# A change to a kernel

A Trainium2 kernel in raw Bass. Each change is traced through the code before it is run; then its result is given, and at the end why.

## The inputs

From the reference program:

~~~python
D_MODEL = 2048
BATCH = 1
SEQ = 256
DEPTH = 1
MIX_WIDTH = D_MODEL
DA_WIDTH = MIX_WIDTH // 2
RW_WIDTH = MIX_WIDTH - DA_WIDTH
DA_HEADS = 8
DA_V_DIM = DA_WIDTH // DA_HEADS
DA_QK_DIM = DA_V_DIM // 2
RW_HEAD_SIZE = 64
RW_HEADS = RW_WIDTH // RW_HEAD_SIZE
RW_DECAY_LORA = 64
RW_A_LORA = 64
RW_GATE_LORA = 160
IN_COLS = 3 * DA_WIDTH + 3 * RW_WIDTH
Q_BLOCK = 128
N_GROUPS = 4
EXPERTS_PER_GROUP = 8
N_EXPERTS = N_GROUPS * EXPERTS_PER_GROUP
TOP_K_IN_GROUP = 2
D_EXPERT = 512
MOE_BLOCK = 128
NORM_EPS = 1e-6
LN_X_EPS = 64e-5
kernel_name = 'hybrid_diffattn_rwkv7_hmoe'
_drawn_inputs = setup_inputs
def setup_inputs(seed: int = 0) -> dict:
    key = jax.random.key(seed)
    keys = iter(jax.random.split(key, 48))
    def nrm(shape, scale):
        return scale * jax.random.normal(next(keys), shape, jnp.float32)
    def uni(shape, lo, hi):
        return jax.random.uniform(next(keys), shape, jnp.float32, lo, hi)
    L, D = DEPTH, D_MODEL
    return {
        'x': nrm((BATCH, SEQ, D), 1.0),
        'g_mix': 1.0 + nrm((L, D), 0.02),
        'w_in': nrm((L, D, IN_COLS), D ** -0.5),
        'w_out': nrm((L, MIX_WIDTH, D), MIX_WIDTH ** -0.5),
        'da_lambda_q1': nrm((L, DA_QK_DIM), 0.1),
        'da_lambda_k1': nrm((L, DA_QK_DIM), 0.1),
        'da_lambda_q2': nrm((L, DA_QK_DIM), 0.1),
        'da_lambda_k2': nrm((L, DA_QK_DIM), 0.1),
        'da_subln_g': 1.0 + nrm((L, DA_V_DIM), 0.02),
        'rw_mu_x': uni((L, 3, D), 0.0, 1.0),
        'rw_mu_rkv': uni((L, 3, RW_WIDTH), 0.0, 1.0),
        'rw_w0': uni((L, RW_WIDTH), -2.5, 0.5),
        'rw_w1': nrm((L, D, RW_DECAY_LORA), D ** -0.5),
        'rw_w2': nrm((L, RW_DECAY_LORA, RW_WIDTH), 0.3 * RW_DECAY_LORA ** -0.5),
        'rw_a0': nrm((L, RW_WIDTH), 0.1),
        'rw_a1': nrm((L, D, RW_A_LORA), D ** -0.5),
        'rw_a2': nrm((L, RW_A_LORA, RW_WIDTH), 0.5 * RW_A_LORA ** -0.5),
        'rw_g1': nrm((L, D, RW_GATE_LORA), D ** -0.5),
        'rw_g2': nrm((L, RW_GATE_LORA, RW_WIDTH), RW_GATE_LORA ** -0.5),
        'rw_k_k': 0.85 + nrm((L, RW_WIDTH), 0.02),
        'rw_k_a': 1.0 + nrm((L, RW_WIDTH), 0.02),
        'rw_r_k': nrm((L, RW_HEADS, RW_HEAD_SIZE), 0.1),
        'rw_ln_w': 1.0 + nrm((L, RW_WIDTH), 0.02),
        'rw_ln_b': nrm((L, RW_WIDTH), 0.01),
        'g_ffn': 1.0 + nrm((L, D), 0.02),
        'moe_w_group': nrm((L, D, N_GROUPS), D ** -0.5),
        'moe_b_group': nrm((L, N_GROUPS), 0.01),
        'moe_w_expert': nrm((L, D, N_EXPERTS), D ** -0.5),
        'moe_b_expert': nrm((L, N_GROUPS, EXPERTS_PER_GROUP), 0.01),
        'moe_w_gate': nrm((L, N_EXPERTS, D, D_EXPERT), D ** -0.5),
        'moe_w_up': nrm((L, N_EXPERTS, D, D_EXPERT), D ** -0.5),
        'moe_w_down': nrm((L, N_EXPERTS, D_EXPERT, D), D_EXPERT ** -0.5),
        'g_final': 1.0 + nrm((D,), 0.02),
    }
def setup_inputs(seed=0):
    import zlib
    import numpy as np
    out = dict(_drawn_inputs(seed))
    spreads = {}
    factors = {'rw_k_k': 29.907,
     'rw_k_a': 3.26,
     'rw_ln_w': 4.867,
     'rw_ln_b': 17.551,
     'moe_b_group': 24.093,
     'moe_b_expert': 15.145,
     'g_final': 7.539,
     'da_lambda_k1': 4.476,
     'da_lambda_q2': 4.53,
     'da_subln_g': 8.0,
     'g_ffn': 3.457}
    for name, (base, spread) in spreads.items():
        noise = np.random.default_rng([zlib.crc32(name.encode()), seed]).standard_normal(out[name].shape)
        drawn = base * np.exp(spread * noise) if base else spread * noise
        out[name] = __import__('jax').numpy.asarray(drawn.astype(out[name].dtype))
    for name, factor in factors.items():
        out[name] = (out[name] * factor).astype(out[name].dtype)
    return out
~~~

## The kernel

This version passes the check below. Parts that the changes do not touch are left out, as marked.

~~~python
import math
from contextlib import ExitStack
import concourse.bass as bass
from concourse import mybir
ALU = mybir.AluOpType
ACT = mybir.ActivationFunctionType
AX = mybir.AxisListType
F32 = mybir.dt.float32
I32 = mybir.dt.int32
P = 128
S = 256
D = 2048
TT = S // P
L = 64
NC = S // L
KT = D // P
CW = 512
MW = D // 2
MT = MW // P
QC = 3 * MW // MT
KQ = KT // 4
NE, NG, EG = 32, 4, 8
DE = 512
B = 32
# ... lines 25 to 32 left out
        self.eng, self.sem, self.start, self.base, self.n = eng, sem, 0, 0, 0
# ... lines 34 to 46 left out
def bcast(ap, n):
    return ap.unsqueeze(2).broadcast_to([ap.shape[0], ap.shape[1], n])
def hybrid_layer(nc, x, g_mix, w_in, w_out, da_lambda_q1, da_lambda_k1, da_lambda_q2, da_lambda_k2, da_subln_g,
# ... lines 50 to 52 left out
    with ExitStack() as ctx:
        def sb(name, shape, dt=F32):
            return ctx.enter_context(nc.sbuf_tensor(name, shape, dt))
        def sem(name):
            return ctx.enter_context(nc.semaphore(name))
        ps = ctx.enter_context(nc.psum_tensor("ps", [P, 8, CW], F32))
        ring = sb("ring", [P, MSLOTS * MSLOT])
        res = sb("res", [P, TT, D])
        xT = sb("xT", [P, KT, S])[:, :, :]
        oT = sb("oT", [P, KT, S])[:, :, :]
        wk = sb("wk", [P, 5376])
        ident = sb("ident", [P, P])
        same16 = sb("same16", [P, P])
        same32 = sb("same32", [P, P])
        same64 = sb("same64", [P, P])
        cross64 = sb("cross64", [P, P])
        causal = sb("causal", [P, 2, P])
        mask2 = sb("mask2", [P, 2, L])
        again = sb("again", [P, S])
        ones = sb("ones", [P, P])
        fold32 = sb("fold32", [P, 32])
        foldr = sb("foldr", [P, P])
# ... lines 75 to 80 stand in the diff
                n *= k
            v = ring[:, off:off + n]
            if len(shape) == 2:
# ... lines 84 to 124 left out
        before = otok.rearrange("p a b -> p (a b)")[:, MW:MW + 4 * S].rearrange("p (a b) -> p a b", a=4)
# ... lines 126 to 134 left out
        for par in range(2):
            amats[par], q = work(q, NC, 4, L)
        ARin, q = work(q, NC, 2, L)
        for par in range(2):
# ... lines 139 to 145 left out
        for par in range(2):
# ... lines 147 to 168 left out
        for par in range(2):
# ... lines 170 to 179 left out
        for par in range(2):
# ... lines 181 to 202 left out
        s_free = sem("early_slots_read")
# ... lines 204 to 272 left out
        s_uov = sem("out_block_added")
# ... lines 274 to 280 left out
        s_le = sem("lambda_exps_ready")
        s_out = sem("outputs_written")
# ... lines 283 to 289 stand in the diff
                n *= k
            v = oTf[:, off:off + n]
# ... lines 292 to 297 left out
        G4 = P // B
        xe, q = place(0, 2, KT, B)
        xg, q = place(q, CW)
        partg, q = place(q, DE)
        silu, q = place(q, FT, B)
        hT, q = place(q, FT, B)
        pick, q = place(q, TT, P)
        pickg, q = place(q, TT, P)
# ... lines 306 to 312 stand in the diff
        br, q0 = work(q0, NG + NE)
        assert q0 == 5376
        lg, q = work(q, TT, NG + NE)
        lm, q = work(q, TT, NG)
        ohg, q = work(q, TT, NG)
# ... lines 318 to 338 left out
        scratch = cmp_.rearrange("p a b -> p (a b)")[:, 0:CW]
        cmp_ = cmp_[:, 0:UNITS, :]
        xtr, q = work(q, 2, 4, P)
        ssb, q = work(q, TT, D // CW)
# ... lines 343 to 346 left out
        shifted, q = work(q, TT)
        unit_i, q = work(q, UNITS + 1)
# ... lines 349 to 362 stand in the diff
        m_lm = sem("group_logits_shifted")
        m_le = sem("group_exps_ready")
# ... lines 365 to 387 left out
        m_xt2 = sem("tokens_turned")
        m_xe = sem("tokens_feature_major")
# ... lines 390 to 398 left out
        m_add = sem("scattered_added")
# ... lines 400 to 410 left out
        NB = NE // G4
# ... lines 412 to 416 left out
        HD = D // 2
        grows = Gs[0:8, :]
        gfin = mslot(1, FT, D)[:, 0, :]
        lastsq = mslot(1, FT, D)[:, 1, :]
        hg = mslot(1, FT, D)[:, 2:2 + TT, :]
        USLOTS = (0, 2, 3)
        QW = HD // G4
        w_in_t = w_in.rearrange("a (k p) n -> p (a k) n", p=P)
        w_out_t = w_out.rearrange("a (k p) n -> p (a k) n", p=P)
        RW0 = 3 * MW
# ... lines 427 to 432 stand in the diff
        HALVES = (4, 6, 7, 9, 10, 12, 13, 14)
        xn = oT.rearrange("p k s -> p (k s)").rearrange("p (t d) -> p t d", t=TT)
        def load_rows(eng, dst, group):
            at = 0
            for v, n in group:
                if len(v.shape) == 3:
                    v = v.rearrange("a b c -> a (b c)")
                eng.dma_start(dst[at:at + n, :], v.rearrange("a (k p) -> (a k) p", p=P)).then_inc(s_rows, 16)
                at += n
        block = ctx.enter_context(nc.Block())
        @block.sync
        def _(sp):
            def load_rkv(n, first=False):
                for kq in range(4):
                    if not first:
                        sp.wait_ge(s_free, n * 4 + (kq - 3))
                    sp.dma_start(eslot[kq].rearrange("p (k n) -> p k n", k=KQ),
                                 w_in_t[:, kq * KQ:(kq + 1) * KQ, bass.ds(n * CW + RW0, CW)]).then_inc(s_ring[kq], 16)
            for t in range(TT):
                sp.dma_start(res[:, t, :], x[0, t * P:(t + 1) * P, :]).then_inc(s_x[t], 16)
            load_rows(sp, rows_b, ((rw_k_k, MT), (rw_k_a, MT), (rw_r_k, MT), (rw_ln_w, MT), (rw_ln_b, MT), (da_subln_g, 1)))
            load_rkv(0, first=True)
            for dst, w in ((w1s, rw_w1), (a1s, rw_a1), (g1s, rw_g1)):
                sp.dma_start(dst, w.rearrange("a (k p) n -> p (a k) n", p=P)).then_inc(s_lora1, 16)
# ... lines 457 to 465 left out
            with sp.Fori(0, MT) as p:
                for kq in range(4):
                    sp.wait_ge(s_free, p * 4 + (4 * RB + kq - 3))
                    sp.dma_start(eslot[kq][:, 0:KQ * QC].rearrange("p (k n) -> p k n", k=KQ),
                                 w_in_t[:, kq * KQ:(kq + 1) * KQ, bass.ds(p * QC, QC)]).then_inc(s_ring[kq], 16)
            def load_out(half, blocks, slots):
                for s in slots:
                    j = blocks[s // 2]
                    sp.wait_ge(s_free, WO + 8 * (1 - half) + 4 * (j // 2) + s - 3)
                    sp.dma_start(eslot[s].rearrange("p (k n) -> p k n", k=4),
                                 w_out_t[:, half * MT + 4 * (s % 2):half * MT + 4 * (s % 2) + 4,
                                         j * CW:(j + 1) * CW]).then_inc(s_ring[s], 16)
# ... lines 478 to 493 stand in the diff
            sp.wait_ge(s_rw, MT)
            def first_chunks(a, b):
                for n in range(a, b):
                    load_chunk((n + LEAD) % MSLOTS, slice(n // CHUNKS, n // CHUNKS + 1), n % CHUNKS,
# ... lines 498 to 503 left out
            sp.wait_ge(s_free, WO + 16)
# ... lines 505 to 521 left out
            for n in range(MSLOTS + 7 * 4 * CHUNKS, NE * CHUNKS):
# ... lines 523 to 528 left out
                for fs, cols, done in ((slice(0, FT), slice(0, HD), m_last[0]), (slice(0, 2), slice(HD, D), m_last[1]),
                                       (slice(2, FT), slice(HD, D), m_ring[s])):
                    sp.dma_start(mslot(s, FT, D)[:, fs, cols], rows_in[:, fs, cols]).then_inc(done, 16)
# ... lines 532 to 542 left out
            for n in range(2 * TT):
                t = n // 2
                if n % 2 == 0:
                    sp.wait_ge(m_fo, t + 1)
                    cols = slice(HD, D)
                else:
                    sp.wait_ge(m_fa, t + 1)
                    cols = slice(0, HD)
                sp.dma_start(out[0, t * P:(t + 1) * P, cols], hg[:, t, cols]).then_inc(s_out, 16)
            sp.wait_ge(s_out, 16 * 2 * TT)
        @block.gpsimd
        def _(pool):
# ... lines 555 to 576 left out
            g.tensor_tensor(fold32[:, :], ident[:, 0:32], ident[:, 32:64], ALU.add).then_inc(s_mask, 1)
# ... lines 578 to 619 left out
            def shift_bonus(n):
                pool.wait_ge(r_bn, n + 1)
                at = projR[:, 2 * MT + n, :]
                g.tensor_scalar(at, at, col(V_LNB + n), None, ALU.add).then_inc(s_bg, 1)
# ... lines 624 to 644 left out
                                     base=P, pattern=[[-1, 2 * P]], channel_multiplier=1))
            assert own.n == DIST_STEPS
            pool.wait_ge(s_on, TT)
# ... lines 648 to 656 stand in the diff
                g.tensor_tensor(hg[:, t, 0:HD], res[:, t, 0:HD], gfin[:, 0:HD], ALU.mult).then_inc(m_hp, 1)
        @block.tensor
        def _(pe):
            mm = pe.matmul
            pe.wait_ge(s_mask, 3)
            def turn(k, t):
                return pe.transpose(ps[:, k // 2, (k % 2) * S + t * P:(k % 2) * S + (t + 1) * P],
                                    xn[:, t, k * P:(k + 1) * P], ident[:, :])
            for k in range(KT - 2):
# ... lines 666 to 670 left out
            pe.transpose(vec_ps[:, NA_ROWS:NA_ROWS + NB_ROWS], rows_b[0:NB_ROWS, :],
                         ident[0:NB_ROWS, 0:NB_ROWS]).then_inc(s_vecT, 1)
# ... lines 673 to 691 left out
            def rkv_block(n, fold=False, outs=False):
                for kq in range(4):
# ... lines 694 to 711 left out
                    last.then_inc(s_free, 1)
# ... lines 713 to 721 left out
            pe.wait_ge(s_mix, KT * 2)
# ... lines 723 to 728 left out
            pe.wait_ge(s_mix, KT * 3)
# ... lines 730 to 771 left out
            def bonus(q, par, bank, at):
                pe.wait_ge(r_am, q * 4 + 4)
                mm(ps[:, bank, at:at + S], same64[:, :], rkrs[par], start=True, stop=True).then_inc(r_bo, 1)
# ... lines 775 to 870 left out
            def project(p, par, steps):
                for i in steps:
# ... lines 873 to 887 left out
                    if half == 1:
                        if c == 2:
                            last.then_inc(s_free, 1)
# ... lines 891 to 893 left out
            for i in range(16):
# ... lines 895 to 915 left out
                if c == 3:
                    last.then_inc(s_free, 1)
# ... lines 918 to 920 left out
            def group_variance(m, bank, at):
                pe.wait_ge(s_csq, m + 1)
                mm(ps[:, bank, at:at + S], same64[:, :], projR[:, m, :], start=True, stop=True).then_inc(s_var, 1)
            def pair(p, par):
                q, qar = p + 1, 1 - par
                at = 0
# ... lines 927 to 956 left out
            def out_tile(jbase, jj, t, half, uses, parts=(0, 1)):
                for u in parts:
# ... lines 959 to 965 left out
                    if t == 1:
                        last.then_inc(s_free, 1)
                if t == 0 and parts[-1] == 1:
                    last.then_inc(s_uo, 1)
            def rwkv_half(n, part):
                if n < 2:
                    pe.wait_ge(s_rw, (MT // 2, MT)[part])
                if part == 0:
                    pe.wait_ge(s_uov, n + 1)
# ... lines 975 to 1031 left out
            for m in range(MT):
                for t in range(TT):
                    last = pe.transpose(ps[:, m // 2, (m % 2) * S + t * P:(m % 2) * S + (t + 1) * P],
                                        otok[:, t * MT + m, :], ident[:, :])
                if m % 2:
                    last.then_inc(s_ot, 1)
# ... lines 1038 to 1047 stand in the diff
                if n == 0:
                    pe.wait_ge(m_wr, 2)
                for c in range(4):
                    k = n // 2 * 4 + c
                    last = mm(ps[:, 6 + n % 2, 0:NG + NE], xtr[:, n % 2, c, :], wr[:, k, :], start=(k == 0),
                              stop=(k == KT - 1))
                if n == HB - 1:
                    last.then_inc(m_lg, 1)
            for n in range(HB + 2):
                if n < HB:
                    pe.wait_ge(s_uov, MT + n + 1)
# ... lines 1059 to 1064 left out
            for _ in range(10):
                mm(ps[:, 0, 0:S], ident[:, :], flat, start=True, stop=True)
# ... lines 1067 to 1071 left out
            mm(ps[:, 1, 0:NE], ones[:, :], mk[:, 0, :], start=True, stop=False)
            mm(ps[:, 1, 0:NE], ones[:, :], mk[:, 1, :], start=False, stop=True).then_inc(m_ps, 1)
            def gather(n, b, u, picks=2):
# ... lines 1075 to 1082 stand in the diff
                pe.wait_ge(m_xg, n + 1)
                for c in range(CW // P):
                    last = pe.transpose(ps[:, 0, c * P:(c + 1) * P], xg[:, c * P:(c + 1) * P], ident[:, :])
                last.then_inc(m_xt2, 1)
            def turn_picks(b, cols=slice(0, P)):
                pe.wait_ge(m_sg, b * 8 + 8)
                pe.wait_ge(m_add, b * 8 + 4)
                for t in range(TT):
                    last = pe.transpose(ps[cols, 4, t * P:(t + 1) * P], pickg[:, t, cols], ident[:, :])
                last.then_inc(m_gt, 1)
            def gate_up(s, par, j, kqs=range(4)):
                w = mslot(s, KT, DE)
# ... lines 1095 to 1116 left out
            def scatter(b, t, rows=slice(0, P), cs=range(G4)):
                for c in cs:
                    pe.wait_ge(m_add, b * 8 + (4 * t + c + 1))
                    mm(ps[:, 4 + c, :], pickT[rows, t, :], yo[rows, c, :], start=True, stop=True).then_inc(m_sc, 1)
            def spread_gain():
                pe.wait_ge(m_gf, 16)
                pe.wait_ge(m_gtc, NB)
                pe.wait_ge(m_add, 8 * (NB - 1) + 4)
# ... lines 1125 to 1141 left out
            def last_expert(landed):
                n, i, par = NE - 1, NB - 1, 1
                pe.wait_ge(m_gf, 18)
                pe.wait_ge(m_gtc, NB)
# ... lines 1146 to 1149 left out
                pe.wait_ge(m_xe, n + 1)
# ... lines 1151 to 1172 left out
                pe.wait_ge(m_add, 8 * NB + 4)
# ... lines 1174 to 1182 left out
            def expert(i, u, last_one, spread=False):
                n = i * 4 + u
                par, nxt = u % 2, (u + 1) % 2
                def landed(j):
                    c = CHUNKS * u + j
                    s = (c + LEAD) % MSLOTS
                    pe.wait_ge(m_ring[s], i * (16 * CYC) + 16 * (c // MSLOTS + 1))
                    return s
                if last_one:
                    last_expert(landed)
                    return
                if u == 1:
                    pe.wait_ge(m_fifth, 16)
                gate_up(landed(1), par, 1).then_inc(m_read, 1)
                gather(n + 1, (i + 1) if u == 3 else i, (u + 1) % 4)
                if u == 1:
                    turn_picks(i)
                fold(n)
                turn_tokens(n + 1)
                pe.wait_ge(m_h, n + 1)
                down(landed(2)).then_inc(m_read, 1)
                if spread:
                    spread_gain()
                pe.wait_ge(m_xe, n + 2)
                gate_up(landed(CHUNKS), nxt, 0).then_inc(m_read, 1)
                if u == 3:
                    pe.wait_ge(m_gtc, i + 1)
                    pe.wait_ge(m_ya, n + 2)
                    pe.wait_ge(m_yv, n + 2)
                    for t in range(TT):
                        scatter(i, t)
            gather(0, 0, 0)
            turn_tokens(0)
            pe.wait_ge(m_xe, 1)
# ... lines 1217 to 1227 left out
            with pe.If(units > 0):
                pe.wait_ge(m_hg, 4)
                with pe.Fori(0, UNITS) as u:
                    with pe.If(units > u):
# ... lines 1232 to 1236 left out
                        pe.wait_ge(m_xe, n + 1)
# ... lines 1238 to 1240 left out
                        pe.wait_ge(m_gtc, u + (NB + 1))
# ... lines 1242 to 1249 left out
        def _(act):
# ... lines 1251 to 1258 left out
            for t in range(TT):
# ... lines 1260 to 1263 left out
                a.activation(rs[:, t:t + 1], ss[:, t:t + 1], ACT.Sqrt, bias=ssv[:, TT + t:TT + t + 1],
                             scale=1.0 / D).then_inc(s_std, 1)
            act.dma_start(lamrow[:, 0, :], da_lambda_q1.broadcast_to([P, 64])).then_inc(s_lam, 16)
            act.dma_start(lamrow[:, 1, :], da_lambda_k1.broadcast_to([P, 64])).then_inc(s_lam, 16)
            act.dma_start(lamrow[:, 2, :], da_lambda_q2.broadcast_to([P, 64])).then_inc(s_lam, 16)
            act.dma_start(lamrow[:, 3, :], da_lambda_k2.broadcast_to([P, 64])).then_inc(s_lam, 16)
# ... lines 1270 to 1275 left out
            def rkv_copies(n):
                for c in range(4):
                    if c < 3:
                        act.wait_ge(s_pr, n * 3 + c + 1)
                    else:
                        act.wait_ge(s_free, n * 4 + 4)
                    a.copy(projR[:, one(n * 4 + c), :], ps[:, c, 0:S]).then_inc(s_prA, 1)
# ... lines 1283 to 1288 left out
            a.copy(tta[64:128, :], ps[64:128, 4, 0:S]).then_inc(s_la, 1)
# ... lines 1290 to 1293 left out
            a.copy(tgp, ps[:, 6, 0:S]).then_inc(s_la, 1)
# ... lines 1295 to 1297 left out
            for half in range(2):
# ... lines 1299 to 1303 left out
                for i in range(4):
                    act.wait_ge(s_l2, 12 * half + (MT + i + 1))
                    a.copy(gate[:, 4 * half + i, :], ps[:, 4 * (1 - half) + i, 0:S]).then_inc(s_l3, 1)
# ... lines 1307 to 1319 left out
            def power(q, n):
                act.wait_ge(r_sq, q * 4 + n + 1)
                a.copy(Wm[second, :, :], ps[second, 2, 0:NC * (L + LB)].rearrange("p (c t) -> p c t", c=NC)[:, :, 0:L]).then_inc(r_sqa, 1)
# ... lines 1323 to 1337 left out
            def last_block_copy(c):
                if c < 3:
                    act.wait_ge(s_pr, (RB - 1) * 3 + c + 1)
                else:
                    act.wait_ge(s_free, 4 * RB)
                a.copy(projR[:, (RB - 1) * 4 + c, :], ps[:, 6 + c % 2, 0:S]).then_inc(s_prA, 1)
# ... lines 1344 to 1362 left out
            def solve_copy(p, par, k):
                c, phase = k // 3, k % 3
                act.wait_ge(r_s, p * 11 + k + 1)
                at = ps[second, 5, phase * L:(phase + 1) * L]
                if phase < 2:
                    a.copy((Rs, SA)[phase][second, :], at).then_inc(r_sw, 1)
                else:
                    a.activation(Hs[(c + 1) % 2][second, :], at, ACT.Copy, scale=hscs[par][second, c:c + 1]).then_inc(r_sw, 1)
            def qkv_copy(p, par, c):
                if c < 2:
                    act.wait_ge(s_pa, p * 2 + c + 1)
                else:
                    act.wait_ge(s_free, p * 4 + (4 * RB + 4))
                a.copy(projA[:, one(p * 3 + c), :], ps[:, 6 + (par + c) % 2, 0:S]).then_inc(s_paA, 1)
            def group_squares(m):
                act.wait_ge(r_yv, m + 2)
                act.wait_ge(r_yw, m + 2)
                a.activation(projR[:, m, :], oT[:, MT + m, :], ACT.Square).then_inc(s_csq, 1)
            def group_std(m):
                act.wait_ge(s_vo, m + 1)
                at = projR[:, MT + m, :]
                a.activation(at, at, ACT.Sqrt).then_inc(s_gsd, 1)
            def pair(p, par, prep=True):
# ... lines 1386 to 1407 left out
                a.copy(oT[second, one(p + MT), :], ps[second, 3, 0:S]).then_inc(r_yw, 1)
                token_k(q, qar)
                qkv_copy(p, par, 2)
            def last_pair(p, par):
# ... lines 1412 to 1420 left out
                a.copy(oT[second, one(p + MT), :], ps[second, 3, 0:S]).then_inc(r_yw, 1)
# ... lines 1422 to 1425 left out
            def head_v(h):
                act.wait_ge(t_vt, h + 1)
                a.copy(vtoks[h % 2].rearrange("p a b -> p (a b)"), ps[:, 6, 0:S]).then_inc(t_vta, 1)
# ... lines 1429 to 1437 left out
            act.sem_inc(s_uov, 2)
# ... lines 1439 to 1443 left out
            for h in range(MT):
                act.wait_ge(t_at, h + 1)
                a.copy(aT.rearrange("p a b -> p (a b)"), ps[:, 6, 0:3 * P]).then_inc(t_ata, 1)
# ... lines 1447 to 1451 left out
                for t in range(TT):
                    act.wait_ge(t_osq, h * 2 + (t + 1))
                    a.activation(osq, otok[:, h + t * MT, :], ACT.Square, accum_out=ssq[:, h + t * MT:h + t * MT + 1]).then_inc(t_osq, 1)
# ... lines 1455 to 1462 left out
            act.sem_inc(m_add, 4)
            act.sem_inc(m_ss, 1)
            act.sem_inc(m_ya, 1)
            act.sem_inc(m_yv, 1)
            for n in range(2 * D // CW):
# ... lines 1468 to 1474 stand in the diff
            act.wait_ge(m_sm, 1)
            a.activation(rs, ss, ACT.Sqrt, bias=eps6, scale=1.0 / D).then_inc(m_sd, 1)
            act.wait_ge(m_lm, 1)
            a.activation(lm, lm, ACT.Exp).then_inc(m_le, 1)
            act.wait_ge(m_de, 1)
            a.activation(m2, m2, ACT.Exp).then_inc(m_ee, 1)
# ... lines 1481 to 1490 stand in the diff
            def gate_sum(n):
                act.wait_ge(m_read, n * CHUNKS + 1)
                a.copy(partg.rearrange("p (f q) -> p f q", f=FT),
                       ps[:, 1, :].rearrange("p (q f) -> p f q", f=FT)).then_inc(m_p, 1)
            def up_sum(n):
                act.wait_ge(m_read, n * CHUNKS + 2)
                a.copy(partu.rearrange("p (f q) -> p f q", f=FT),
# ... lines 1498 to 1505 left out
            def outputs(n, u):
                act.wait_ge(m_read, n * CHUNKS + CHUNKS)
                a.copy(yo[u * B:(u + 1) * B, 0, :], ps[0:B, 3, :])
                a.copy(yo[u * B:(u + 1) * B, 1, :], ps[B:2 * B, 3, :]).then_inc(m_ya, 1)
# ... lines 1510 to 1516 left out
            def last_expert():
                n = NE - 1
                act.wait_ge(m_gf, 17)
                a.copy(gfin, ps[:, 4:8, :].rearrange("p a b -> p (a b)")).then_inc(m_gf, 1)
                gate_sum(n)
                act.wait_ge(m_lp, TT + 1)
                a.copy(pickg.rearrange("p a b -> p (a b)"), ps[:, 0, 0:S]).then_inc(m_lp, 1)
                act.wait_ge(m_sel, n + 1)
                a.activation(silu.rearrange("p f b -> p (f b)"), ps[:, 3, 0:FT * B], ACT.Silu).then_inc(m_sil, 1)
# ... lines 1526 to 1528 left out
                a.copy(yo[:, 0, 0:QW], ps[:, 3, 0:QW]).then_inc(m_lp, 1)
                act.wait_ge(m_read, NE * CHUNKS)
                a.copy(yo[:, 1, 0:QW], ps[:, 2, 0:QW]).then_inc(m_lp, 1)
# ... lines 1532 to 1534 left out
                for t in range(TT):
# ... lines 1536 to 1538 left out
                    a.activation(rs[:, t:t + 1], ssl[:, t, 1:2], ACT.Sqrt, bias=ssv[:, t:t + 1],
                                 scale=1.0 / D).then_inc(m_fd, 1)
            def expert(i, u, last_one):
                if last_one:
                    last_expert()
                    return
                n = i * 4 + u
                sums(n)
                tokens(n + 1)
# ... lines 1548 to 1557 stand in the diff
            act.wait_ge(m_tab, 1)
            units = act.value_load(unit_i[0:1, UNITS:UNITS + 1], min_val=0, max_val=UNITS)
            for u in range(4):
                expert(NB - 1, u, u == 3)
            with act.If(units > 0):
                with act.Fori(0, UNITS) as u:
                    with act.If(units > u):
# ... lines 1565 to 1571 stand in the diff
                    act.sem_inc(m_turn, 1)
                act.wait_ge(m_fin, 1)
                for t in range(TT):
                    act.wait_ge(m_fs, 2 * TT + t)
                    a.activation(lastsq, res[:, t, :], ACT.Square, accum_out=ss[:, t:t + 1]).then_inc(m_fs, 1)
                    act.wait_ge(m_fs, 2 * TT + t + 1)
                    a.activation(rs[:, t:t + 1], ss[:, t:t + 1], ACT.Sqrt, bias=eps6, scale=1.0 / D).then_inc(m_redo, 1)
# ... lines 1579 to 1583 left out
        def _(dve):
# ... lines 1585 to 1587 left out
            for t in range(TT):
# ... lines 1589 to 1593 left out
                v.tensor_scalar(ssv[:, TT + t:TT + t + 1], ssv[:, t:t + 1], 1.0 / D, 1e-6, ALU.mult, ALU.add).then_inc(s_hsq, 1)
# ... lines 1595 to 1597 left out
                for half in (slice(0, D // 2), slice(D // 2, D)):
                    v.tensor_scalar(xn[:, t, half], res[:, t, half], rs2[:, t:t + 1], None, ALU.mult).then_inc(s_xn, 1)
            dve.wait_ge(s_vecT, 1)
            v.tensor_copy(vec[:, 0:NA_ROWS + NB_ROWS], vec_ps).then_inc(s_vec, 1)
# ... lines 1602 to 1668 left out
            def decay_sums(n, first=False):
                lwf = lw.rearrange("p a b -> p (a b)")
                at = slice(n * S, n * S + S) if isinstance(n, int) else bass.ds(n * S, S)
# ... lines 1672 to 1705 left out
            first, second = slice(0, L), slice(L, P)
# ... lines 1707 to 1722 left out
            def bonus(q, bank, at):
# ... lines 1724 to 1726 left out
                v.tensor_tensor(vp, vp, ps[:, bank, at:at + S].unsqueeze(1), ALU.mult).then_inc(r_bn, 1)
# ... lines 1728 to 1798 left out
            def variance(m, bank, at):
                dve.wait_ge(s_var, m + 1)
                v.tensor_scalar(projR[:, MT + m, :], ps[:, bank, at:at + S], 1.0 / L, 64e-5, ALU.mult, ALU.add).then_inc(s_vo, 1)
# ... lines 1802 to 1813 left out
            def solve_copy(p, par, k):
                c, phase = k // 3, k % 3
                dve.wait_ge(r_s, p * 11 + k + 1)
                at = ps[first, 4, phase * L:(phase + 1) * L]
                if phase < 2:
                    v.tensor_copy((Rs, SA)[phase][first, :], at).then_inc(r_sv, 1)
                else:
                    if c == 0:
                        dve.wait_ge(r_h, p + 1)
                    v.tensor_scalar(Hs[(c + 1) % 2][first, :], at, hscs[par][first, c:c + 1], None, ALU.mult).then_inc(r_sv, 1)
            def pair(p, par, prep=True):
# ... lines 1825 to 1863 left out
                v.tensor_copy(oT[first, one(p + MT), :], ps[first, 1, 0:S].unsqueeze(1)).then_inc(r_yv, 1)
                if p + 3 < MT:
                    unit_keys(p + 3)
            def last_pair(p, par):
# ... lines 1868 to 1876 left out
                v.tensor_copy(oT[first, one(p + MT), :], ps[first, 1, 0:S].unsqueeze(1)).then_inc(r_yv, 1)
# ... lines 1878 to 1882 left out
            def add_rwkv_tile(n):
                t, j = n % 2, n // 2
                if t == 0:
# ... lines 1886 to 1893 stand in the diff
                for c in range(2):
                    dve.wait_ge(t_sc, h * 2 + c + 1)
# ... lines 1896 to 1917 left out
            def head_output(h):
                dve.wait_ge(t_o, h + 1)
                v.tensor_copy(otok.rearrange("p (t h) d -> p t h d", t=TT)[:, :, h:h + 1, :],
                              ps[:, 7, 0:S].rearrange("p (t d) -> p t d", t=TT).unsqueeze(2)).then_inc(t_ov, 1)
# ... lines 1922 to 1942 left out
            for t in range(TT):
                ot = otok[:, t * MT:(t + 1) * MT, :]
                v.tensor_tensor(ot, ot, bcast(rst[:, t * MT:(t + 1) * MT], P), ALU.mult).then_inc(s_on, 1)
# ... lines 1946 to 1953 left out
            for n in range(2 * D // CW):
                j, t = n // 2, n % 2
                if t == 0:
# ... lines 1957 to 1968 stand in the diff
            def rows(q, n):
                return q.unsqueeze(2).broadcast_to([P, TT, n])
            def repeat(q, n):
                return q.unsqueeze(1).broadcast_to([P, TT, n])
# ... lines 1973 to 1978 left out
            dve.wait_ge(m_ss, 2 * D // CW + 1)
            v.tensor_reduce(ss, ssb, AX.X, ALU.add).then_inc(m_sm, 1)
            dve.wait_ge(m_sd, 1)
# ... lines 1982 to 1988 stand in the diff
            own.join()
            groups, experts = lg[:, :, 0:NG], lg[:, :, NG:NG + NE]
            first_max(groups, m1, ohg, NG)
            v.tensor_tensor(lm, groups, rows(m1, NG), ALU.subtract).then_inc(m_lm, 1)
            op(v.tensor_scalar(eqs[:, :, 0:NG], ohg, -1.0, -NEG, ALU.add, ALU.mult))
            for t in range(TT):
                own.mark(v.tensor_tensor(experts[:, t, :].rearrange("p (g n) -> p g n", g=NG),
                                         experts[:, t, :].rearrange("p (g n) -> p g n", g=NG),
                                         bcast(eqs[:, t, 0:NG], EG), ALU.add))
# ... lines 1998 to 2006 left out
            def pick_tokens(e0):
                for u in range(G4):
                    for t in range(TT):
                        v.tensor_scalar(pick[:, t, u * B:(u + 1) * B], iota4[:, 0:B], slot[:, t, one(e0 + u)],
                                        rs2[:, t:t + 1], ALU.is_equal, ALU.mult).then_inc(m_s, 1)
            def gate_picks(e0):
                for u in range(G4):
                    for t in range(TT):
                        v.tensor_scalar(pickg[:, t, u * B:(u + 1) * B], iota4[:, 0:B], slot[:, t, one(e0 + u)],
                                        gk[:, t, one(e0 + u)], ALU.is_equal, ALU.mult).then_inc(m_sg, 1)
            def hidden(n):
                dve.wait_ge(m_sil, n + 1)
                v.tensor_tensor(hT, silu, ps[:, 3, 0:FT * 2 * B].rearrange("p (f c b) -> p f c b", c=2, b=B)[:, :, 1, :],
                                ALU.mult).then_inc(m_h, 1)
            def outputs(n, u):
# ... lines 2022 to 2038 stand in the diff
            own.mark(v.tensor_scalar(gt1, m2, 1.0, None, ALU.add))
            own.join()
# ... lines 2041 to 2048 left out
            own.mark(v.tensor_scalar(thr, iota4[:, 0:XB], float(B), None, ALU.mult))
# ... lines 2050 to 2065 left out
            def last_add(h, t, banks):
                dve.wait_ge(m_ld, 2 * h + t + 3)
                at = res[:, t, h * HD:(h + 1) * HD].rearrange("p (c q) -> p c q", c=G4)
                v.tensor_tensor(at, at, ps[:, banks:banks + G4, 0:QW], ALU.add).then_inc(m_hg, 1)
            def first_squares(t):
                dve.wait_ge(m_fs, t + 1)
                v.tensor_scalar(ssv[:, t:t + 1], ssl[:, t, 0:1], 1.0 / D, 1e-6, ALU.mult, ALU.add).then_inc(m_sm, 1)
            def last_expert():
# ... lines 2074 to 2081 left out
                v.tensor_tensor(hT.rearrange("p f b -> p (f b)"), silu.rearrange("p f b -> p (f b)"),
                                ps[:, 1, 0:FT * B], ALU.mult).then_inc(m_h, 1)
# ... lines 2084 to 2090 left out
            def expert(i, u, last_batch):
                n = i * 4 + u
                if last_batch and u == 3:
# ... lines 2094 to 2106 stand in the diff
            units = dve.value_load(unit_i[0:1, UNITS:UNITS + 1], min_val=0, max_val=UNITS)
            for u in range(4):
                expert(NB - 1, u, True)
            dve.wait_ge(m_add, 8 * NB + 4)
            with dve.If(units > 0):
                dve.wait_ge(m_fd, TT)
                dve.wait_ge(m_hp, TT)
                with dve.Fori(0, UNITS) as u:
                    with dve.If(units > u):
# ... lines 2116 to 2120 left out
                        for t in range(TT):
                            v.tensor_scalar(pick[:, t, 0:B], iota4[:, 0:B], shifted[:, t:t + 1], rs2[:, t:t + 1],
                                            ALU.is_equal, ALU.mult).then_inc(m_s, 1)
                            v.tensor_scalar(pickg[:, t, 0:B], iota4[:, 0:B], shifted[:, t:t + 1], gk[:, t, bass.ds(e, 1)],
# ... lines 2125 to 2130 stand in the diff
                        dve.wait_ge(m_add, u * 8 + (8 * NB + 12))
                        dve.sem_inc(m_turn, 1)
                    dve.sem_inc(m_turn, 1)
                dve.sem_inc(m_fin, 1)
                for t in range(TT):
                    own.mark(v.tensor_tensor(hg[:, t, 0:HD], res[:, t, 0:HD], gfin[:, 0:HD], ALU.mult))
# ... lines 2137 to 2166 left out
    got = tuple(r.results[0][f"out_{i}_dram"] for i in range(len(_OUTS)))
    return got[0]
~~~

## The check

Each version is built for the chip and then run in the instruction-level simulator with its race detector on. The run must end, and the outputs must be finite and agree with the reference within bounds. A version can fail by a data race, a semaphore race, a deadlock, NaN or inf, wrong values, a read of memory that it has not written, or a refusal by the build. The simulator fills memory that was never written with NaN and refuses most reads of bytes that still belong to an earlier tile. The race detector takes semaphore waits and drains, with what follows from them, as order. Queue order serves between TensorE's matmuls and transposes, except in the row-tile case below; on another engine it does not order a compute instruction's write after an earlier compute instruction's read, whatever the distance. It also counts as data races, when nothing orders them, two engines on one PSUM bank and 32-partition quadrant, reads included; two matmuls from different row tiles of one tiling mode into one bank and quadrant; and two Pool instructions in which different Q7 cores both read or both write the same 16 partitions, the cores being counted from each operand's start partition. A wait on an engine's compute instruction covers its earlier compute instructions. Most reads of SBUF or PSUM bytes last written under another tensor's name are refused, padding included.

## Change 1, to the kernel above

~~~diff
--- before.py
+++ after.py
@@ -75,6 +75,8 @@
         ssv = sb("ssv", [P, 2 * TT])
         vec = sb("vec", [P, 161])
         small = sb("small", [P, 48])
+        gl = sb("gl", [P, KT])[:, :]
+        gq = vec[:, 145:145 + KT]
         def area(off, *shape):
             n = 1
             for k in shape:
@@ -283,7 +285,15 @@
         vec_ps = ps[:, 7, 0:NA_ROWS + NB_ROWS]
         xTf = xT.rearrange("p k s -> p (k s)")
         oTf = oT.rearrange("p k s -> p (k s)")
-        xh = xTf.rearrange("p (t d) -> p t d", t=TT)
+        hp = xTf.rearrange("p (t k q) -> p t k q", t=TT, k=KT)
+        hflat = xTf.rearrange("p (t d) -> p t d", t=TT)
+        QW4 = CW // KT
+        def hcols(t, j):
+            return hp[:, t, :, j * QW4:(j + 1) * QW4]
+        def natural(t, j):
+            return hcols(t, j).rearrange("p k q -> p q k")
+        def paired(ap):
+            return ap.rearrange("p (q k) -> p q k", k=KT)
         def place(off, *shape):
             n = 1
             for k in shape:
@@ -306,7 +316,6 @@
         pickT, q = place(q, TT, P)
         partu, _ = place(q, DE)
         assert q <= KT * S
-        gvec = oTf[:, KT * S - D:KT * S]
         yo, q = work(0, G4, CW)
         wr, _ = work(0, KT, NG + NE)
         wland, q0 = work(4764, KT * (NG + NE))
@@ -349,14 +358,12 @@
         unit_i = unit_i.bitcast(I32)
         assert q <= 4764
         m_lr = sem("router_weights_landed")
-        m_gv = sem("ffn_gain_landed")
         m_wr = sem("router_weights_gathered")
         m_gf = sem("g_final_landed_spread_copied")
         m_io = sem("iotas_made")
         m_ss = sem("ffn_squares_ready")
         m_sm = sem("ffn_squares_summed")
         m_sd = sem("ffn_std_ready")
-        m_xh = sem("h_scaled")
         m_xt = sem("h_turned")
         m_xa = sem("h_feature_major")
         m_lg = sem("logits_done")
@@ -427,6 +434,7 @@
         RB = 3 * MW // CW
         WO = 4 * RB + 4 * MT
         ROW_LOADS = 11
+        ROUTER_LOADS = 4 * 3 + 3
         DIST_STEPS = 2 + MT + 3
         SOLVES = ((0, 1), (2,), (3, 4), (5, 6), (7,), (8,), (9,), (10,), (11,))
         DENSE = (4, 2, 2, 3, 2, 3, 2, 3, 3)
@@ -478,16 +486,18 @@
             load_out(1, (0, 1), range(ESLOTS))
             sp.wait_ge(r_yv, MT + 1)
             sp.wait_ge(r_yw, MT + 1)
-            sp.dma_start(wland[:, 0:KT * NG].rearrange("p (j m) -> p j m", j=4),
-                         moe_w_group.rearrange("a (j p k) n -> p (a j) (k n)", p=P, k=4)).then_inc(m_lr, 16)
-            sp.dma_start(wland[:, KT * NG:].rearrange("p (j m) -> p j m", j=4),
-                         moe_w_expert.rearrange("a (j p k) n -> p (a j) (k n)", p=P, k=4)).then_inc(m_lr, 16)
+            for a in range(4):
+                at = slice(a * QW4, (a + 1) * QW4)
+                for dst, w, n in ((wland[at, 0:KT * NG], moe_w_group, NG), (wland[at, KT * NG:], moe_w_expert, NE)):
+                    sp.dma_start(dst.rearrange("p (j m) -> p j m", j=4),
+                                 w.rearrange("o (j q a k) n -> (o q) a j (k n)", j=4, q=QW4, a=4)[:, a, :, :]).then_inc(m_lr, 16)
+                sp.dma_start(gl[at, :].rearrange("p (j k) -> p j k", j=4),
+                             g_ffn.rearrange("o (j q a k) -> (o q) a j k", j=4, q=QW4, a=4)[:, a, :, :]).then_inc(m_lr, 16)
+            sp.dma_start(gq, g_ffn.rearrange("o (q k) -> (o q) k", k=KT)).then_inc(m_lr, 16)
             sp.dma_start(br[:, 0:NG], moe_b_group.broadcast_to([P, NG])).then_inc(m_lr, 16)
             sp.dma_start(br[:, NG:NG + NE], moe_b_expert.rearrange("a g n -> a (g n)").broadcast_to([P, NE])).then_inc(m_lr, 16)
             load_out(1, (2, 3), range(ESLOTS))
             load_out(0, (0, 1), range(ESLOTS))
-            sp.wait_ge(s_free, WO + 8)
-            sp.dma_start(gvec, g_ffn.broadcast_to([P, D])).then_inc(m_gv, 16)
             def load_chunk(s, e, j, done):
                 sp.dma_start(mslot(s, 1, MSLOT), (wg_t, wu_t, wd_t)[j][:, e, :]).then_inc(done, 16)
             sp.wait_ge(s_oT, 4)
@@ -648,9 +658,11 @@
             g.iota(iotai, pattern=[[0, G4], [1, B]], base=1, channel_multiplier=0).then_inc(m_io, 1)
             pool.wait_ge(m_io, 1)
             g.tensor_copy(iota4, iotai).then_inc(m_io, 1)
-            pool.wait_ge(m_lr, 16 * 4)
-            g.tensor_copy(wr[:, :, 0:NG], wland[:, 0:KT * NG].rearrange("p (k n) -> p k n", k=KT)).then_inc(m_wr, 1)
-            g.tensor_copy(wr[:, :, NG:NG + NE], wland[:, KT * NG:].rearrange("p (k n) -> p k n", k=KT)).then_inc(m_wr, 1)
+            pool.wait_ge(m_lr, 16 * ROUTER_LOADS)
+            g.tensor_tensor(wr[:, :, 0:NG], wland[:, 0:KT * NG].rearrange("p (k n) -> p k n", k=KT), bcast(gl, NG),
+                            ALU.mult).then_inc(m_wr, 1)
+            g.tensor_tensor(wr[:, :, NG:NG + NE], wland[:, KT * NG:].rearrange("p (k n) -> p k n", k=KT), bcast(gl, NE),
+                            ALU.mult).then_inc(m_wr, 1)
             pool.wait_ge(m_gf, 18)
             for t in range(TT):
                 pool.wait_ge(m_hg, t + 1)
@@ -1038,10 +1050,9 @@
             pe.wait_ge(s_oT, 4)
             HB = 2 * D // CW
             def turn_block(n):
-                pe.wait_ge(m_xh, n + 1)
+                pe.wait_ge(s_uov, MT + 2 + n + 1)
                 for c in range(4):
-                    cols = xh[:, n % 2, n // 2 * CW:(n // 2 + 1) * CW].rearrange("p (q k) -> p k q", k=4)
-                    last = pe.transpose(ps[:, n % 4, c * P:(c + 1) * P], cols[:, c, :], ident[:, :])
+                    last = pe.transpose(ps[:, n % 4, c * P:(c + 1) * P], hcols(n % 2, n // 2)[:, c::4, :], ident[:, :])
                 last.then_inc(m_xt, 1)
             def logits(n):
                 pe.wait_ge(m_xa, n + 1)
@@ -1075,8 +1086,8 @@
                 pe.wait_ge(m_s, b * 8 + (2 * u + picks))
                 for t in range(TT):
                     for c in range(G4):
-                        cols = xh[:, t, :].rearrange("p (q k) -> p k q", k=KT)
-                        last = mm(ps[c * B:(c + 1) * B, 0, :], pick[:, t, u * B:(u + 1) * B], cols[:, 4 * c:4 * c + 4, :], start=(t == 0), stop=(t == TT - 1),
+                        last = mm(ps[c * B:(c + 1) * B, 0, :], pick[:, t, u * B:(u + 1) * B],
+                                  hflat[:, t, c * CW:(c + 1) * CW], start=(t == 0), stop=(t == TT - 1),
                                   tile_position=(0, c * B))
                 last.then_inc(m_g, 1)
             def turn_tokens(n):
@@ -1468,7 +1479,7 @@
                 j, t = n // 2, n % 2
                 act.wait_ge(s_uov, MT + 2 + n + 1)
                 act.wait_ge(m_ss, n + 1)
-                a.activation(scratch, res[:, t, j * CW:(j + 1) * CW], ACT.Square,
+                a.activation(scratch.rearrange("p (k q) -> p k q", k=KT), hcols(t, j), ACT.Square,
                              accum_out=ssb[:, t, j:j + 1]).then_inc(m_ss, 1)
                 act.wait_ge(m_xt, n + 1)
                 a.copy(xtr[:, n % 2, :, :].rearrange("p a b -> p (a b)"), ps[:, n % 4, :]).then_inc(m_xa, 1)
@@ -1481,10 +1492,6 @@
             def tokens(n):
                 act.wait_ge(m_g, n + 1)
                 a.copy(xg, ps[:, 0, :]).then_inc(m_xg, 1)
-            def turned(n, par):
-                act.wait_ge(m_xt2, n + 1)
-                a.copy(xe[:, par, :, :].rearrange("p (j c) s -> p c j s", c=4),
-                       ps[:, 0, :].rearrange("p (c j s) -> p c j s", c=4, j=G4)).then_inc(m_xe, 1)
             def turned_picks(b, rows=slice(0, P)):
                 act.wait_ge(m_gt, b + 1)
                 a.copy(pickT[rows, :, :].rearrange("p a b -> p (a b)"), ps[rows, 4, 0:S]).then_inc(m_gtc, 1)
@@ -1548,10 +1555,8 @@
                 if u == 1:
                     turned_picks(i)
                 gates(n)
-                turned(n + 1, (u + 1) % 2)
                 outputs(n, u)
             tokens(0)
-            turned(0, 0)
             with act.Fori(0, NB - 1) as i:
                 for u in range(4):
                     expert(i, u, False)
@@ -1565,7 +1570,6 @@
                         n = u + NE
                         tokens(n)
                         turned_picks(u + NB, slice(0, B))
-                        turned(n, 0)
                         sums(n)
                         gates(n)
                         outputs(n, 0)
@@ -1886,8 +1890,8 @@
                     dve.wait_ge(s_uo, j + 1)
                 else:
                     dve.wait_ge(s_free, WO + 2 * j + 2)
-                at = res[:, t, j * CW:(j + 1) * CW]
-                v.tensor_tensor(at, at, ps[:, 4 + t, :], ALU.add).then_inc(s_uov, 1)
+                v.tensor_tensor(natural(t, j), paired(res[:, t, j * CW:(j + 1) * CW]), paired(ps[:, 4 + t, :]),
+                                ALU.add).then_inc(s_uov, 1)
             def head_max(h):
                 if h:
                     dve.wait_ge(t_p, h)
@@ -1957,12 +1961,8 @@
                     dve.wait_ge(s_uo, 4 + j + 1)
                 else:
                     dve.wait_ge(s_free, WO + 8 + 2 * j + 2)
-                at = res[:, t, j * CW:(j + 1) * CW]
-                v.tensor_tensor(at, at, ps[:, 4 + t, :], ALU.add).then_inc(s_uov, 1)
-                if n == 0:
-                    dve.wait_ge(m_gv, 16)
-                dve.wait_ge(s_uov, MT + 2 + n + 1)
-                v.tensor_tensor(xh[:, t, j * CW:(j + 1) * CW], at, gvec[:, j * CW:(j + 1) * CW], ALU.mult).then_inc(m_xh, 1)
+                at = natural(t, j)
+                v.tensor_tensor(at, at, paired(ps[:, 4 + t, :]), ALU.add).then_inc(s_uov, 1)
             def op(ins):
                 own.mark(ins)
                 own.join()
@@ -1982,7 +1982,7 @@
             own.mark(v.reciprocal(rs2, rs))
             own.join()
             dve.wait_ge(m_lg, 1)
-            dve.wait_ge(m_lr, 16 * 4)
+            dve.wait_ge(m_lr, 16 * ROUTER_LOADS)
             for t in range(TT):
                 own.mark(v.scalar_tensor_tensor(lg[:, t, :], ps[:, 6 + t, 0:NG + NE], rs2[:, t:t + 1], br, ALU.mult,
                                                 ALU.add))
@@ -2022,17 +2022,27 @@
                 dve.wait_ge(m_read, n * CHUNKS + CHUNKS)
                 v.tensor_copy(yo[u * B:(u + 1) * B, 2, :], ps[2 * B:3 * B, 3, :])
                 v.tensor_copy(yo[u * B:(u + 1) * B, 3, :], ps[3 * B:4 * B, 3, :]).then_inc(m_yv, 1)
-            def add(b):
+            def add(b, first=False):
                 for t in range(TT):
                     for c in range(G4):
                         dve.wait_ge(m_sc, b * 8 + (4 * t + c + 1))
                         at = res[:, t, c * CW:(c + 1) * CW]
-                        v.tensor_tensor(at, at, ps[:, 4 + c, :], ALU.add).then_inc(m_add, 1)
+                        if first:
+                            v.tensor_tensor(paired(at), natural(t, c), paired(ps[:, 4 + c, :]), ALU.add).then_inc(m_add, 1)
+                        else:
+                            v.tensor_tensor(at, at, ps[:, 4 + c, :], ALU.add).then_inc(m_add, 1)
+            def turned(n, par):
+                dve.wait_ge(m_xt2, n + 1)
+                v.tensor_tensor(xe[:, par, :, :].rearrange("p (j c) s -> p c j s", c=4),
+                                ps[:, 0, :].rearrange("p (c j s) -> p c j s", c=4, j=G4),
+                                gq.rearrange("p (j c) -> p c j", c=4).unsqueeze(3).broadcast_to([P, 4, G4, B]),
+                                ALU.mult).then_inc(m_xe, 1)
             pick_tokens(0)
             dve.wait_ge(m_ps, 2)
             own.mark(v.tensor_copy(more, ps[:, 1, 0:NE]))
             own.join()
             dve.sem_inc(m_cnt, 1)
+            turned(0, 0)
             dve.wait_ge(m_le, 1)
             op(v.tensor_reduce(pgrp, lm, AX.X, ALU.add))
             dve.wait_ge(m_ee, 1)
@@ -2094,13 +2104,16 @@
                     last_expert()
                     return
                 hidden(n)
+                turned(n + 1, (u + 1) % 2)
                 outputs(n, u)
                 if u == 2 and not last_batch:
                     pick_tokens(i * 4 + 4)
                     gate_picks(i * 4 + 4)
                 if u == 3:
-                    add(i)
-            with dve.Fori(0, NB - 1) as i:
+                    add(i, first=isinstance(i, int) and i == 0)
+            for u in range(4):
+                expert(0, u, False)
+            with dve.Fori(1, NB - 1) as i:
                 for u in range(4):
                     expert(i, u, False)
             dve.wait_ge(m_tab, 1)
@@ -2125,6 +2138,7 @@
                                             ALU.is_equal, ALU.mult).then_inc(m_sg, 1)
                         dve.sem_inc(m_s, 2 * (G4 - 1))
                         dve.sem_inc(m_sg, 2 * (G4 - 1))
+                        turned(u + NE, 0)
                         hidden(u + NE)
                         outputs(u + NE, 0)
                         add(u + NB)
~~~

### Trace

1. Inventory, in diff order.
- New `gl` [P,16] (64 B per partition) and view `gq = vec[:,145:161]`.
- `xh` becomes `hp`/`hflat` on xT, with `hcols`, `natural` and `paired` (QW4 = 32).
- `gvec`, `m_gv` and `m_xh` go; `ROUTER_LOADS` = 15.
- SP: 12 sliced loads, `gq` and two biases on `m_lr`; `s_free` WO+8 wait and gvec load removed.
- Pool: `wr` = `wland` × `gl`.
- PE: `turn_block` waits on `s_uov` and reads `hcols(..)[:, c::4, :]`; `gather` reads `hflat`.
- ACT: squares read `hcols`; `turned` leaves ACT.
- DVE: both out-projection adds write xT; `add(first)` returns the sum to res; `turned` multiplies by `gq`; block 0 is peeled.

2. Does the layout agree with itself? `natural(t,j)` and `paired` are both [P,32,16]. Feature j*512+q*16+k goes to hp[k][32j+q], that is flat k*128+Q with Q = feature//16. Block c of `hflat` holds k = 4c..4c+3 over Q = 0..127, the order the old `cols[:, 4*c:4*c+4, :]` gave. The gather is the same matrix without gain.

3. Router order. `hcols(t,j)[:, c::4, :]` takes k = c, c+4, c+8, c+12, so transposed partition 32a+q holds feature 512j+16q+4a+c. The load `(j q a k)` with j=4, q=32, a=4 puts 512j+16q+4a+k on partition 32a+q, column block 4j+k. `logits` uses `wr` index n//2*4+c = 4j+c. They match, and `gl` follows the same pattern. `bcast(gl, NG)` is [P,16,4] and `bcast(gl, NE)` [P,16,32]; both match `wr`. GpSimd reads only SBUF there.

4. Expert gain. After `turn_tokens`, partition Q, columns (c j s), holds feature 16Q+4j+c. `gq[Q, 4j+c]` is g_ffn[16Q+4j+c], and the view `p (j c) -> p c j` broadcast to [P,4,4,32] agrees with the PSUM view. Each operand has three free dims, which the three 3-D patterns of a tensor_tensor (the Trainium skill, DVE scalar operands page) allow if the partition is counted apart, as its SBUF page describes operands. One tensor input is in PSUM, which is legal.

5. Count on `m_lr`: 4×3+1+2 = 15, so 240. Pool waits `16 * ROUTER_LOADS` before `wr`; DVE waits the same before its logits, ahead of `turned(0, 0)`. Both new sources have landed whole.

6. Who else uses vec columns 145..160? `vec_ps` fills 0:NA_ROWS+NB_ROWS; NB_ROWS is 5×8+1 = 41 from the printed list, and NA_ROWS is left out. Derived columns may live at 145 and up. The load sits behind `r_yv` and `r_yw` at MT+1; `group_squares(7)` waits for that same 9, so all pairs are over. Later readers of those columns are not printed.

7. First-half adds now write xT earlier. `add_rwkv_tile` waits on `s_uo` or `s_free` from PE. The qkv projections reading xT are issued before the rwkv halves, which wait for `s_rw`; a wait on a later PE instruction covers them. Another tenant of xT during the heads would be a hazard; none is printed.

8. Second add: `v.tensor_tensor(at, at, paired(ps...))` reads what DVE wrote in the first half. ACT gives 2 to `s_uov`, DVE 8 more. PE waits `s_uov` MT+n+1: n=0 gives 9, past the 3 of the first tile; n=4 gives 13; n=7 gives 16. DVE then waits on PE's `s_uo`/`s_free`. That is a semaphore chain, so DVE's read-after-write is ordered.

9. Removed `m_xh`. PE and ACT wait `s_uov` ≥ MT+2+n+1: 11 for n=0, 18 for n=7, exactly after second add n. Bank n%4 reuse rests on `logits` waiting `m_xa`, unchanged; banks 0-3 are free by `s_oT` 4. `scratch` as (k q) has 16×32 = 512 elements, equal to the input.

10. Removed SP wait. `load_out(0, (0,1), range(ESLOTS))` at its slot s=3 already waits WO+8+0+3-3 = WO+8, so nothing is lost.

11. Can `turned(0,0)` deadlock? DVE waits for `m_xt2` 1; PE needs `m_s` 2 (given by `pick_tokens(0)`), then ACT's `tokens(0)`. ACT reaches that after waiting `m_lm` and `m_de`. Between `pick_tokens(0)` and DVE's `m_ee` wait the printed lines contain no `m_de` increment, so it came earlier; ACT's exps do not wait on DVE's later work. The circle stays open.

12. Steady state, n=5. PE: gate_up, gather(6), turn_picks, fold(5), turn_tokens(6), wait `m_h` 6, down, wait `m_xe` 7. ACT: sums, tokens(6), picks, gates(5), outputs. DVE: `hidden(5)` needs gates(5), giving `m_h` 6; `turned(6)` needs `m_xt2` 7, before the `m_h` wait on PE; outputs(5) needs down. No cycle. Bank 0: ACT's copy precedes the transposes through `m_xg`, DVE's read follows `m_xt2`, and the next gather follows `m_xe`. xe[0] was last read by PE before the transposes.

13. Does ACT losing `turned` drop order PE used? Scatter waits `m_gtc`, `m_ya` and `m_yv` itself; down waits `m_h`, which implies the silu; bank 1 reuse in `gate_up` comes after fold(n). Fold's own waits are left out and unchanged. For the final expert, `turned(31, 1)` runs at u=2, making `m_xe` 32 for PE's n+1. Extra units wait `m_xt2` u+33, giving PE's wait u+33.

14. Residual. Block 0 `add(0, first=True)` writes all 2×4 chunks of res from `natural(t,c)` plus PSUM. Calls with i=1..6 come from `Fori(1, NB-1)`, block 7 separately, so first applies once. The condition `isinstance(i, int)` is true for the peeled call only. Later DVE adds on res are separated by `m_sc` from PE, itself behind `m_add`. Later readers of res come after block 0's adds.

15. Builder rules. Source `(o q)` merges a size-1 `o`; `pe.transpose` gets a [P,4,32] operand for a 128-row output. The gather's moving operand was already three-dimensional, but no printed transpose was. The Trainium skill does not say whether the builder minds; the element count, 128, is right, and the operand fits a strided 4-D layout.

16. Weighing: every count and permutation closes. The riskiest access is the early write of xT through `natural`, closed against printed readers by the `s_uo`/`s_free` waits; the remaining doubts are vec columns 145..160, unseen tenants of xT and the three-dimensional transpose operand. No failure follows from a printed line, so a pass is forecast.

Verdict before the run: it passes the check (chance of passing: 77 in 100).

### Result

The version was refused by the build.

~~~text
AssertionError: matmul: the stationary operand (lhsT) lowers to [[4096, 128], [512, 4], [1, 32]], which must be a [K, M] pattern with exactly one free dimension (got 3 dims including the partition dim); slice or rearrange lhsT so its free dims merge (the compiler back end: "RHS AP can only have one free dimension")
  line 2179, in kernel: hybrid_layer(nc, *args)
  line 670, in hybrid_layer: @block.tensor
  line 1072, in _: turn_block(n - 1)
  line 1055, in turn_block: last = pe.transpose(ps[:, n % 4, c * P:(c + 1) * P], hcols(n % 2, n // 2)[:, c::4, :], ident[:, :])
~~~

## Trying a fix

Step 15 raised this as a doubt about the [P,4,32] operand. In the message, 4096 is the partition step of xT, `[512, 4]` the four k of `c::4` and `[1, 32]` the q run of `QW4`. Two free dims cannot merge, since the step 512 differs from 32. A repair must pass single runs of 32, keeping partition 32a+q.

~~~diff
--- before.py
+++ after.py
@@ -1053,5 +1053,8 @@
                 pe.wait_ge(s_uov, MT + 2 + n + 1)
                 for c in range(4):
-                    last = pe.transpose(ps[:, n % 4, c * P:(c + 1) * P], hcols(n % 2, n // 2)[:, c::4, :], ident[:, :])
+                    for a in range(4):
+                        last = mm(ps[a * QW4:(a + 1) * QW4, n % 4, c * P:(c + 1) * P],
+                                  hcols(n % 2, n // 2)[:, 4 * a + c, :], ident[:, :], start=True, stop=True,
+                                  tile_position=(0, a * QW4))
                 last.then_inc(m_xt, 1)
             def logits(n):
~~~

Each stationary operand is now 128 partitions by one run of 32, and its product with `ident` lands on partitions 32a to 32a+31. Four column tiles fill the 128 partitions, as `gather` does, so `wr` and `gl` keep their order. They share one row tile, and only the last of the 16 matmuls raises `m_xt`. Risks left are another reader of vec columns 145..160, an unseen tenant of xT and any builder refusal that the first one hid. Chance of passing: 68 in 100.

The patched version passed the check.

The run confirms that one run of 32 per stationary operand is accepted and that the layout, counts and waits pass; the patched version was not run on a chip. The patch cures the fault. It spends 16 plain matmuls per block where four transposes stood. "A repair must pass single runs of 32" is too strict: it holds only while the stationary operand is read straight from this layout. A layout of `hp`, or a copy made first, that gives each data slice one free dim of 128 elements would also meet the rule.

## Why change 1 failed

The deciding rule comes from the build's message, which quotes the compiler back end for it: the stationary operand is a [K, M] pattern with exactly one free dimension. Before the change, the slice of `xh` kept to it: `rearrange("p (q k) -> p k q", k=4)` followed by `cols[:, c, :]` left one free dim, with step 4 and count 128. Spreading the features over `hp` took that away.

On a chip. The build refuses this version, so no program exists and nothing reaches a chip.

The trace in hindsight. Step 15 looked at the right operand and let it go. It counted 128 elements, wrote "the operand fits a strided 4-D layout", and compared it with the gather's three-dimensional operand. That comparison crosses roles: the gather's three-dimensional operand, the removed `cols[:, 4 * c:4 * c + 4, :]`, was the moving one, while the data of a transpose is the stationary one. The Trainium skill's TensorE page gives a matmul as `lhsT.T @ rhs` and a transpose as `in.T @ identity`, so the data takes the place of lhsT.

The printed code hinted at the limit, since other printed stationary slices, such as `pick[:, t, u * B:(u + 1) * B]`, have one free dim. Step 3 already listed k = c, c+4, c+8, c+12 over 32 columns, from which the steps follow. Step 16 named the operand only as a remaining doubt, behind the early write of xT. Its other two doubts, vec columns 145..160 and unseen tenants of xT, did not show in the run of the patched version.

To carry over. When a change of layout alters what `pe.transpose` or the lhsT of a matmul reads, write out the slice as [step, count] pairs and check that its free dims merge into one. A moving operand with several free dims is no precedent for the stationary one.
